# A change to a kernel

A Trainium2 kernel in raw Bass. Each change is traced through the code before it is run; then its result is given, and at the end why.

## The inputs

From the reference program:

~~~python
D_MODEL = 1024
BATCH = 1
SEQ = 512
DEPTH = 1
HEAD_DIM = 64
ROPE_DIM = HEAD_DIM // 4
ROPE_THETA = 500000.0
DIFF_HEADS = 4
DIFF_V_DIM = 2 * HEAD_DIM
NSA_HEADS = 8
NSA_KV_HEADS = 2
NSA_GROUP = NSA_HEADS // NSA_KV_HEADS
N_BRANCH = 3
CMP_BLOCK = 32
CMP_STRIDE = 16
CMP_HIDDEN = 4 * HEAD_DIM
SEL_BLOCK = 64
SEL_TOP_N = 16
WINDOW = 512
D_FF = 2816
Q_BLOCK = 128
SEL_Q_CHUNK = 64
MIX_WIDTH = DIFF_HEADS * DIFF_V_DIM + NSA_HEADS * HEAD_DIM
IN_SIZES = (DIFF_HEADS * 2 * HEAD_DIM, DIFF_HEADS * 2 * HEAD_DIM, DIFF_HEADS * DIFF_V_DIM,
            NSA_HEADS * HEAD_DIM) + (NSA_KV_HEADS * HEAD_DIM,) * 6 + (NSA_HEADS * N_BRANCH,)
IN_WIDTH = sum(IN_SIZES)
EPS = 1e-6
NEG_INF = -1e30
FORCE_SCORE = 1e9
DEPTH_2 = 2
N_MEM = 256
MIX_WIDTH_2 = D_MODEL
MEM_HEADS = 4
MEM_WIDTH = MEM_HEADS * HEAD_DIM
MAIN_WIDTH = MIX_WIDTH_2 - MEM_WIDTH
SB_HEADS = MAIN_WIDTH // HEAD_DIM
CONV_WIDTH = 3
D_FF_2 = -(-8 * D_MODEL // (3 * 256)) * 256
N_A_LAYERS = DEPTH_2 // 2
def setup_inputs(seed=0):
    out = dict(first_inputs(seed))
    for name, value in second_inputs(seed + 1).items():
        if name != "x":
            out[name + "_2"] = value
    return out
def setup_inputs(seed=0):
    import zlib
    import numpy as np
    out = dict(_drawn_inputs(seed))
    spreads = {}
    factors = {'lambda_k1': 8.0,
     'lambda_q2': 8.0,
     'cmp_pe_k': 8.0,
     'mix_norm_2': 3.147,
     'kv_norm_2': 37.273,
     'ffn_norm_2': 4.401,
     'mem_norm_2': 8.0,
     'final_norm_2': 8.23}
    for name, (base, spread) in spreads.items():
        noise = np.random.default_rng([zlib.crc32(name.encode()), seed]).standard_normal(out[name].shape)
        drawn = base * np.exp(spread * noise) if base else spread * noise
        out[name] = jnp.asarray(drawn.astype(out[name].dtype))
    for name, factor in factors.items():
        out[name] = (out[name] * factor).astype(out[name].dtype)
    return out
~~~

## The kernel

This version passes the check below. Parts that the changes do not touch are left out, as marked.

~~~python
from contextlib import ExitStack
import numpy as np
import concourse.bass as bass
from concourse import mybir
P = 128
S = 512
NT = S // P
D = 1024
KC = D // P
FF = 2816
FC = FF // P
M = 256
DH = 64
# ... lines 14 to 16 left out
NCMP = 31
# ... lines 18 to 20 left out
RING = 4
LOADS = RING // 2
PARTS = [("gu0", 2 * FC), ("down0", FC), ("mem0", 4),
         ("proj1", 31), ("out1", 8), ("gu1", 2 * FC), ("down1", FC), ("mem1", 4),
# ... lines 25 to 28 left out
for _name, _n in PARTS:
    U0[_name] = _u
    _u += _n
NUNITS = _u
NLOAD = -(-NUNITS // RING) * RING
GAINS = ["mem", "ff1_pre", "ff1_post", "mix_pre", "mix_post", "ff2_pre", "ff2_post",
         "mixA", "ffnA", "kv", "mixB", "ffnB", "final"]
GCOL = {g: KC * i for i, g in enumerate(GAINS)}
# ... lines 37 to 42 left out
K_ONE, K_NEG, K_TRI, K_ID, K_COS, K_SIN, K_ROW = 0, 128, 256, 384, 512, 1024, 1536
NCONST = K_ROW + 32
B_ID, B_CAUSAL, B_STRICT, B_CMP = 0, 128, 256, 384
NCONSTB = B_CMP + NT * 32
# ... lines 47 to 59 stand in the diff
              + [x for j in range(4) for x in (("dk", j), ("w1k", j))] + [("ks", 0), ("kw", 0), ("dq", 0), ("dq", 1), ("w1v", 0), ("dq", 2), ("w1v", 1), ("dq", 3), ("w1v", 2),
                 ("nq", 0), ("w1v", 3), ("nq", 1), ("nq", 2), ("nq", 3)]),
    "mem1": [("mk", 2), ("mk", 3), ("mv", 2), ("mv", 3)],
    "projA": [("qa", 0), ("qa", 1)] + [x for c in range(6) for x in (("cg", c), ("cu", c), ("cb", c))],
# ... lines 64 to 68 left out
def bank_of(part, n, t):
    slot = n + (len(PROJ["projB"]) if part == "kv" else 0)
    if part not in MEM_BESIDE or slot < 4:
        return dict(slot=slot, bank=n % 4, free=t - 3 if n >= 4 else 0, after=False)
    if part == "kv" and slot >= 16:
        return dict(slot=slot, bank=slot - (14 if slot < 18 else 12), free=0, after=True)
    if slot >= 18:
        return dict(slot=slot, bank=slot - 16, free=0, after=True)
    return dict(slot=slot, bank=slot % 2, free=t - 3 if slot < 6 else t - 1, after=False)
def mem_event(part, slot):
    slots = MEM_SLOTS[MEM_BESIDE[part]] if part in MEM_BESIDE else ()
    return slots.index(slot) if slot in slots else None
OUT_ORDER = {"out1": tuple(range(KC)), "outA": (0, 1, 2, 3, 4, 6, 7, 5), "outB": (6, 7, 0, 1, 2, 3, 4, 5)}
# ... lines 82 to 87 left out
for _part, _units in PROJ.items():
    JOBS[_part] = []
    _n = 0
# ... lines 91 to 148 left out
def number_quads():
    plans, s, q, e, o = {}, 0, 0, 0, 0
    for part in ("mix1", "mixA", "mixB"):
        plans[part] = attention_quads(part)
        for x in plans[part]:
            x["q"], x["e"], x["o"] = q, e, o
            for m, y in enumerate(x["members"]):
# ... lines 156 to 163 left out
ATT, NSTEP = number_quads()
EVENTS = {part: attention_events(qs) for part, qs in ATT.items()}
QUADS = [x for part in ("mix1", "mixA", "mixB") for x in ATT[part]]
# ... lines 167 to 172 stand in the diff
Y_ORDER = {"down0": (5, 6, 7, 0, 1, 2, 3, 4), "down1": (5, 6, 7, 0, 1, 2, 3, 4)}
XBANK = (0, 1, 2, 3, 4, 7, 5, 6)
LASTX = (0, 0, KC - 1, KC - 1)
SIDE = {"ff1": 2, "proj1": 2, "ff2": 3, "projA": 2, "ffnA": 2, "projB": 2, "kv": 2, "ffnB": 2}
SSQ_AT = {"ff1": 3, "proj1": 3, "ff2": 4, "projA": 3, "ffnA": 3, "projB": 3, "ffnB": 3}
# ... lines 178 to 181 left out
def program(nc, xT, memT, wstream, small, consts, constsb, out):
    F, R, BF = mybir.dt.float32, mybir.dt.float32r, mybir.dt.bfloat16
    ALU, ACT, AX = mybir.AluOpType, mybir.ActivationFunctionType, mybir.AxisListType
    ctx = ExitStack()
    with ctx:
        def sb(name, shape, dt=F):
            return ctx.enter_context(nc.sbuf_tensor(name, shape, dt))
        def sem(name):
            return ctx.enter_context(nc.semaphore(name))
        X = sb("X", [P, KC, S])
        XH = sb("XH", [P, KC, S], R)
        XL = sb("XL", [P, KC, S], R)
        W = sb("WORK", [P, FC, S])
        RAW = sb("RAW", [P, RING, D])
        WH = sb("WH", [P, RING, KC, P], R)
        WL = sb("WL", [P, RING, KC, P], R)
        HH = sb("HH", [P, 2, S], R)
        HL = sb("HL", [P, 2, S], R)
        RSTD = sb("RSTD", [P, S])
        LNV = sb("LNV", [P, S])
        SQ = sb("SQ", [P, 2, S])
# ... lines 203 to 207 left out
        PT = sb("PT", [P, 2, S])
        CST = sb("CST", [P, NCONST])
        CSB = sb("CSB", [P, NCONSTB], BF)
# ... lines 211 to 218 left out
        HID = sb("HID", [P, 2, 2, 2 * NCMP])
        KCT = sb("KCT", [P, 32])
        VC = sb("VC", [32, P])
        EPSB = sb("EPSB", [P, 1])
        RSTDM = sb("RSTDM", [P, M])
        LT = sb("LT", [P, 2, S])
        PS = ctx.enter_context(nc.psum_tensor("PS", [P, 8, S], F))
        Q = W
# ... lines 227 to 235 left out
        BH = HH[:, :, :].rearrange("p a b -> p (a b)")[:, 0:16 * 2 * NCMP].rearrange("p (l n) -> p l n", l=16)
        BL = HL[:, :, :].rearrange("p a b -> p (a b)")[:, 0:16 * 2 * NCMP].rearrange("p (l n) -> p l n", l=16)
        BT = PT[:, :, :].rearrange("p a b -> p (a b)")[:, 0:16 * 2 * NCMP]
        ONES, NEGS, TRI = CST[:, K_ONE:K_ONE + P], CST[:, K_NEG:K_NEG + P], CST[:, K_TRI:K_TRI + P]
        IDF = CST[:, K_ID:K_ID + P]
# ... lines 241 to 247 left out
        IDB = CSB[:, B_ID:B_ID + P]
        def split_x(stage, k, cols=S):
# ... lines 250 to 253 left out
        def gain(name, k):
            return SM[:, GCOL[name] + k:GCOL[name] + k + 1]
# ... lines 256 to 268 left out
        sq_ready = sem("sq_ready")
        sq_added = sem("sq_added")
        ssq_done = sem("ssq_done")
        ln_done = sem("ln_done")
        rstd_ready = sem("rstd_ready")
# ... lines 274 to 287 left out
        y_scaled = sem("y_scaled")
# ... lines 289 to 310 left out
        conv_done = sem("conv_done")
        sb_qk, sb_clip, sb_exp, sb_ln = sem("sb_qk"), sem("sb_clip"), sem("sb_exp"), sem("sb_ln")
        sb_l, sb_hi, sb_lo = sem("sb_l"), sem("sb_hi"), sem("sb_lo")
# ... lines 314 to 319 stand in the diff
        SBSTEPS = [(2 * c + r, j) for c in range(6) for j in range(NT - 1, -1, -1) for r in range(2)]
        def y_wait(eng, part, k):
            if part.startswith("out"):
                eng.wait_ge(unit_done, U0[part] + k + 1)
                return
            n = Y_ORDER[part].index(k) if part in Y_ORDER else k
# ... lines 326 to 329 left out
        def x_wait(eng, part, k):
            own = X_ON_DVE[part]
            a = sum(len(X_ON_DVE[p]) for p in POSTS[:POSTS.index(part)])
            if k in own:
                eng.wait_ge(xd_ready, a + own.index(k) + 1)
            else:
                eng.wait_ge(xp_ready, KC * POSTS.index(part) - a + k + 1 - sum(n < k for n in own))
# ... lines 337 to 342 left out
        def _(sp):
            def load_x(j):
                sp.dma_start(X[:, 2 * j:2 * j + 2, :].rearrange("p a b -> p (a b)"),
                             xT[:, 2 * j * S:(2 * j + 2) * S]).then_inc(x_in[j], 16)
            sp.dma_start(SM[:, :], small).then_inc(small_in, 16)
            sp.dma_start(RAW[:, 0, :], wstream[0][:, 0:D]).then_inc(first_in, 16)
            load_x(0)
            sp.dma_start(RAW[:, 1, :], wstream[0][:, D:2 * D]).then_inc(loaded[0], 16)
# ... lines 351 to 353 left out
            sp.dma_start(CST[:, :], consts).then_inc(consts_in, 16)
            for s in range(1, LOADS):
                sp.dma_start(RAW[:, 2 * s:2 * s + 2, :].rearrange("p a b -> p (a b)"),
                             wstream[s]).then_inc(loaded[s], 16)
            sp.dma_start(CSB_IN, constsb).then_inc(consts_in, 16)
            with sp.Fori(1, NLOAD // RING) as i:
                for s in range(LOADS):
                    sp.wait_ge(split_ready, i * RING + (2 * s + 2 - RING))
# ... lines 362 to 369 stand in the diff
        def _(pool):
            def split_unit(v, i=None):
                s = v % RING
# ... lines 373 to 388 left out
            def update_x(part):
                for k in range(KC):
                    if k in X_ON_DVE[part]:
                        continue
                    pool.wait_ge(y_scaled, KC * POSTS.index(part) + k + 1)
                    pool.tensor_tensor(X[:, k, :], X[:, k, :], TMP[:, k % 2, :],
                                       ALU.add).then_inc(xp_ready, 1)
            def low_softplus(a, b):
                for t, (h, j) in list(enumerate(SBSTEPS))[a:b]:
# ... lines 398 to 402 left out
            split_units(0, U0["gu1"] + POOL_X_AT)
            update_x("out1")
            split_units(U0["gu1"] + POOL_X_AT, U0["outB"] + 2)
            low_softplus(0, 8)
# ... lines 407 to 412 stand in the diff
                if v >= NLOAD:
                    return
                n = 16 * (v // RING + 1)
# ... lines 416 to 419 left out
                act.activation(WH[:, v % RING, :, :].rearrange("p a b -> p (a b)"), RAW[:, v % RING, :],
                               ACT.Copy).then_inc(hi_done, 1)
# ... lines 422 to 425 left out
            def round_x(src, gain_name, ready, chunks=range(KC)):
                for k in chunks:
                    ready(k)
                    act.activation(split_x(gain_name, k)[0], src(k), ACT.Copy, scale=gain(gain_name, k)
                                   ).then_inc(xh_ready, 1)
            def squares(name, src, n, ready=None, after=None):
                for k in range(n):
                    if ready:
                        ready(k)
                    if k >= 2:
                        act.wait_ge(sq_added, ADD0[name] + max(k - 2, 1))
                    act.activation(SQ[:, k % 2, :], src(k), ACT.Square).then_inc(sq_ready, 1)
                    if after:
                        after(k)
            def rstd(name, n, bank, dst=None, cols=S):
                act.wait_ge(ssq_done, NIDX[name] + 1)
                ln = LNV[:, :] if dst is None else dst
                act.activation(ln, PS[:, bank, 0:cols], ACT.Ln, bias=EPSB[:, 0:1],
                               scale=1.0 / (n * P)).then_inc(ln_done, 1)
                act.wait_ge(ln_done, NIDX[name] + 1)
                act.activation(RSTD[:, :] if dst is None else dst, ln, ACT.Exp,
                               scale=-0.5).then_inc(rstd_ready, 1)
            def rstd_mem():
                rstd("mem", KC, 6, RSTDM[:, :], M)
            def mem_split(l, n):
# ... lines 451 to 453 left out
                elif 2 <= n < 6:
                    act.wait_ge(mem_in, 16 * (l + 1))
                    for k in (2 * n - 4, 2 * n - 3):
                        act.activation(split_x("mem", k)[0], mem_piece(k), ACT.Copy, scale=gain("mem", k)
# ... lines 458 to 464 stand in the diff
                    if k == KC - 1 and before_last:
                        before_last()
                    ready(k)
# ... lines 468 to 474 stand in the diff
            def pre_norm_mem(name, part, mem):
                n = KC * POSTS_MEM.index(mem)
                def copy_back(k):
                    act.wait_ge(xn_ready, KC * XN["proj1" if mem == "mem0" else "projA"] + k + 1)
                    act.activation(X[:, k, :], PS[:, XBANK[k], :], ACT.Copy).then_inc(xc_done, 1)
                for k in range(KC):
                    if k == 0:
                        refill(mem, 1, 0)
                    if k == 2:
                        refill(mem, 1, 1)
# ... lines 485 to 487 left out
                    act.activation(XH[:, k, :], PS[:, XBANK[k], :], ACT.Copy, scale=gain(name, k)
# ... lines 489 to 491 left out
                    if k in (4, 5):
                        refill(mem, 1, k - 2)
                copy_back(KC - 1)
                squares(name, lambda k: X[:, k, :], KC, lambda k: act.wait_ge(xc_done, n + k + 1))
# ... lines 496 to 498 left out
            def post_norm(name, part):
                def ready(k):
# ... lines 501 to 507 left out
            def post_norm_mem(name, part):
                order = Y_ORDER[part]
                def after(n):
                    if order[n] in YC:
                        act.activation(YC[order[n]], PS[:, order[n], :], ACT.Copy).then_inc(y_copied, 1)
                squares(name, lambda n: PS[:, order[n], :], KC, lambda n: y_wait(act, part, order[n]), after)
# ... lines 514 to 518 left out
            def round_o(chunks, ready):
                for k in chunks:
                    ready(k)
                    act.activation(XH[:, k, :], W[:, k, :], ACT.Copy).then_inc(xh_ready, 1)
            def x_updated(stage):
                return lambda k: act.wait_ge(x_ready, KC * XU[stage] + k + 1)
            def x_normed(part):
                return lambda k: x_wait(act, part, k)
            def xh_left(part, stage):
                def ready(k):
                    n = OUT_ORDER[part].index(k)
                    if n < KC - 1:
                        act.wait_ge(xh_used, (KC - 1) * XH_USERS.index(part) + n + 1)
# ... lines 532 to 535 left out
            def gate_up(l):
                u0 = U0[f"gu{l}"]
                def step(f, slot, i=None):
# ... lines 539 to 546 left out
                    act.activation(SQ[:, slot, :], TMP[:, slot, :], ACT.Silu).then_inc(silu_done, 1)
# ... lines 548 to 555 left out
                for k in range(2):
                    act.wait_ge(h_ready, FC * l + k + 1)
                    act.activation(HH[:, k, :], W[:, k, :], ACT.Copy).then_inc(hk_hi, 1)
                step(FC - 2, 0)
                step(FC - 1, 1)
            def down(l):
# ... lines 562 to 564 left out
                act.activation(XH[:, LASTX[l], :], W[:, FC - 1, :], ACT.Copy).then_inc(last_hi, 1)
# ... lines 566 to 580 left out
            def refill(part, n, off=0):
                for u in range(U0[part] + off, U0[part] + off + n):
                    unit(u)
                    round_unit(u + RING)
# ... lines 585 to 661 left out
            def round_b(kv):
                act.wait_ge(b_tmp, 16 * (kv + 1))
                act.activation(HH[:, :, :].rearrange("p a b -> p (a b)")[:, 0:32 * NCMP], BT,
                               ACT.Copy).then_inc(b_hi, 1)
# ... lines 666 to 669 left out
            def raw_hidden():
                act.activation(Y0[0:2 * NCMP, 0:256], PS[0:2 * NCMP, 6, 0:256], ACT.Copy).then_inc(hid_raw, 1)
            def sb_exp_ln(t):
                e = ESLOT[t % 4][:, 0:S - SBSTEPS[t][1] * P]
                act.wait_ge(sb_clip, t + 1)
                act.activation(e, e, ACT.Exp).then_inc(sb_exp, 1)
                act.wait_ge(sb_exp, t + 1)
                act.activation(e, e, ACT.Ln, bias=1.0).then_inc(sb_ln, 1)
# ... lines 678 to 714 left out
            def next_input(part, closed):
                if part == "projA":
                    chunks = OUT_ORDER["outA"][6:7] if closed else OUT_ORDER["outA"][0:6]
                elif part == "projB":
                    chunks = (KC - 1,) if closed else range(KC - 1)
                else:
                    return
                for k in chunks:
                    if k < KC - 1:
                        act.wait_ge(xh_used, (KC - 1) * XH_USERS.index(part) + k + 1)
                    if part == "projB":
                        act.activation(XH[:, k, :], X[:, k, :], ACT.Copy, scale=gain("kv", k)).then_inc(xh_ready, 1)
                    else:
# ... lines 728 to 731 left out
                        act.activation(XH[:, k, :], W[:, k, :], ACT.Copy).then_inc(xh_ready, 1)
# ... lines 733 to 738 left out
            round_x(lambda k: X[:, k, :], "ff1_pre", x_loaded, range(2))
            round_unit(1)
            pre_norm("ff1_pre", x_loaded, chunks=range(2, KC), middle=lambda: (round_unit(2), round_unit(3)))
            act.wait_ge(lam_sum, 1)
            act.activation(LAM[:, 2:4], PS[:, 6, 0:2], ACT.Exp).then_inc(lam_exp, 1)
            act.activation(SUMS[:, :, :].rearrange("p a b -> p (a b)"), CST[:, K_NEG:K_NEG + 2 * P],
                           ACT.Copy).then_inc(sums_ready, 1)
# ... lines 746 to 752 left out
            act.wait_ge(cmp_done, 1)
            act.activation(KCT[:, 0:NCMP], PS[:, 6, 0:NCMP], ACT.Copy).then_inc(cmp_taken, 1)
            act.activation(VC[0:NCMP, :], PS[0:NCMP, 7, 0:P], ACT.Copy).then_inc(cmp_taken, 1)
# ... lines 756 to 762 stand in the diff
            post_norm_mem("ff2_post", "down1")
            pre_norm_mem("mixA", "down1", "mem1")
            project("projA")
            round_o((5,), lambda k: act.wait_ge(conv_done, k + 1))
            refill("outA", KC - 1)
            pre_norm("ffnA", xh_left("outA", "mixA"))
# ... lines 769 to 771 left out
            pre_norm("mixB", x_updated("ffnA"), lambda: refill("down2", 2, FC - 2))
# ... lines 773 to 775 left out
            def sb_weights(t):
# ... lines 777 to 780 left out
                act.activation(ASLOT[t % 4][:, 0:w], PS[:, t % SBANKS, 0:w], ACT.Exp).then_inc(sb_a, 1)
# ... lines 782 to 786 left out
            round_o(OUT_ORDER["outB"], lambda k: act.wait_ge(sb_o, k + 1) if k < 6 else
                    act.wait_ge(o_taken, 10 + k - 5))
            refill("outB", KC - 1)
            pre_norm("ffnB", xh_left("outB", "mixB"))
# ... lines 791 to 799 stand in the diff
                pe.matmul(o, wh, xh, start=start, stop=False)
                pe.matmul(o, wh, xl, start=False, stop=False)
                return pe.matmul(o, wl, xh, start=False, stop=stop)
            def have(u, i=None):
                pe.wait_ge(split_ready, u + 1 if i is None else i * RING + (u + 1))
            def features(u, bank, stage, cols=S, first=False, i=None, release=False):
                have(u, i)
                for k in range(KC):
                    if first:
                        pe.wait_ge(xn_ready, KC * XN[stage] + k + 1)
                    mm = three(PS[:, bank, 0:cols], WH[:, u % RING, k, :], WL[:, u % RING, k, :],
                               *split_x(stage, k, cols), k == 0, k == KC - 1)
                    if release and k < KC - 1:
                        mm.then_inc(xh_used, 1)
                mm.then_inc(unit_done, 1)
            def side_by_side(units, stage, alone=0, join=0, copied=None):
                steps = [(k, units[0]) for k in range(alone)] + [(k, x) for x in units[1:] for k in range(alone)]
                steps += [(k, x) for k in range(alone, KC) for x in units]
                for n, (k, (u, bank)) in enumerate(steps):
                    if k == 0 or n == 0:
                        if (u, bank) == units[0] and not alone:
                            for v, _ in units:
                                have(v)
                        elif alone:
# ... lines 824 to 831 stand in the diff
                        pe.wait_ge(xn_ready, KC * XN[stage] + k + 1)
                    mm = three(PS[:, bank, :], WH[:, u % RING, k, :], WL[:, u % RING, k, :],
                               *split_x(stage, k), k == 0, k == KC - 1)
                    if k == KC - 1:
                        mm.then_inc(unit_done, 1)
            def mem_units(part, norm):
                copied = 3 * POSTS_MEM.index(part)
                if part == "mem0":
                    pe.wait_ge(y_copied, 2)
                    pe.wait_ge(mem_sum, 1)
                    pe.matmul(PS[:, 6, 0:M], ONES, MEM_ACC, start=True, stop=True).then_inc(ssq_done, 1)
                for j, x in enumerate(JOBS[part]):
# ... lines 844 to 849 left out
                    if j == 2 and part == "mem0":
                        pe.wait_ge(ln_done, NIDX["mem"] + 1)
                    for k in range(KC):
                        mm = three(PS[:, 5 + j // 2, (j % 2) * M:(j % 2 + 1) * M], WH[:, u % RING, k, :],
# ... lines 854 to 857 left out
                    mm.then_inc(unit_done, 1)
            def ssq(name, bank):
                if name.startswith("sub"):
# ... lines 861 to 873 stand in the diff
                u0 = U0[f"gu{l}"]
                n = SIDE[stage]
                side_by_side([(u0 + j, j) for j in range(n)], stage, 2 if stage == "ff1" else 0)
                for j in range(n, 4):
                    if j == SSQ_AT[stage]:
# ... lines 879 to 881 left out
                        if l == 0:
                            pe.wait_ge(lam_prod, 1)
                            pe.matmul(PS[:, 6, 0:2], ONES, LAM[:, 0:2], start=True, stop=True).then_inc(lam_sum, 1)
# ... lines 885 to 897 left out
            def down(l):
                u0 = U0[f"down{l}"]
                def step(k, order=range(KC), i=None):
# ... lines 901 to 904 left out
                    for c in order:
                        if k == 0 and c == 0:
                            pe.wait_ge(gu_free, FC * (l + 1))
                        mm = three(PS[:, c, :], WH[:, u % RING, c, :], WL[:, u % RING, c, :],
                                   HH[:, k % 2, :], HL[:, k % 2, :], k == 0, False)
                    mm.then_inc(unit_done, 1)
# ... lines 911 to 920 left out
                for c in range(KC + LAG_C):
                    for k, n in ((FC - 2, c), (FC - 1, c - LAG_C)):
# ... lines 923 to 933 left out
                        mm = three(PS[:, bank, :], WH[:, (u0 + k) % RING, bank, :],
                                   WL[:, (u0 + k) % RING, bank, :], hi, lo, False, k == FC - 1)
                        if n == KC - 1:
                            mm.then_inc(unit_done, 1)
                        elif k == FC - 1:
                            mm.then_inc(y_done, 1)
            def flip(x):
# ... lines 941 to 947 left out
                for t in range(2 if x["kind"] == "mv" else NT):
                    mm = pe.transpose(PS[:, flip_bank(x), t * P:(t + 1) * P], turned_in[:, t * P:(t + 1) * P], IDF)
                mm.then_inc(flipped, 1)
            def compress(x):
                kv, t, u = int(x["kind"] == "w1v"), x["j"], x["u"]
                have(u)
                if t == 0:
# ... lines 955 to 957 left out
                    else:
                        pe.wait_ge(rstd_ready, NIDX["mix_pre"] + 1)
                for n in range(4):
# ... lines 961 to 966 left out
                    mm = pe.matmul(o, BH[:, l, :], wl, start=False, stop=l == 15)
                mm.then_inc(unit_done, 1)
            def hidden_turned(kv):
                pe.wait_ge(hid_raw, kv + 1)
                for hc in range(2):
                    mm = pe.transpose(PS[:, 7, hc * DH:hc * DH + 2 * NCMP],
# ... lines 973 to 986 left out
            def sb_tail(t):
# ... lines 988 to 991 left out
                for n in range(NT - j):
                    col, width, m = n * P, w - n * P, SUMS[:, 1 if n == 0 else 0, :]
                    for part in (XH, XL):
                        mm = pe.matmul(bank[:, col:w], m, part[:, (t - 2 * n) % 8, sb_cols(t - 2 * n, width)], start=False,
# ... lines 996 to 1072 left out
            def two_scores(part, ys):
# ... lines 1074 to 1078 left out
                for y in ys:
# ... lines 1080 to 1089 left out
                    mm = pe.matmul(PS[:, score_bank(y), 0:n], Q[r, c, i * P:(i + 1) * P], k, start=True,
# ... lines 1091 to 1095 left out
                for y in ys:
                    i = y["tile"]
                    if kind == "cmp":
                        mm = pe.matmul(PS[:, y["s"] % 4, 0:n], IDB, CSB[:, B_CMP + 32 * i:B_CMP + 32 * i + n],
                                       start=False, stop=True)
                    else:
                        mm = pe.matmul(PS[:, y["s"] % 4, n - P:n], IDB, CSB[:, B_CAUSAL:B_CAUSAL + P],
# ... lines 1103 to 1115 left out
            def transposes(x, b):
# ... lines 1117 to 1121 left out
                for y in x["members"]:
# ... lines 1123 to 1129 left out
                    mm = pe.transpose(PS[0:kp, 4 + e % 2, n * P:(n + 1) * P], src[:, b * P:b * P + kp], IDF)
                mm.then_inc(tr_done, 1)
            def values(part, x, b):
# ... lines 1133 to 1137 left out
                if x["o"] == 5:
                    pe.wait_ge(ln_done, NIDX["sub3"] + 1)
# ... lines 1140 to 1148 left out
                for g in range(2):
# ... lines 1150 to 1159 left out
                    mm = pe.matmul(o, v, PT[0:kp, e % 2, g * w:(g + 1) * w], start=start, stop=stop,
                                   skip_group_check=True)
                mm.then_inc(pv_done, 1)
            def attention(part):
                events, turns = EVENTS[part]
                for k in range(len(events) + 4):
# ... lines 1166 to 1171 left out
                    if part == "mix1" and k < len(events) and events[k]["last"] and 1 <= events[k]["t"] - SUB_AT <= 4:
                        h = events[k]["t"] - SUB_AT - 1
                        pe.wait_ge(o_taken, 4)
                        if h:
                            pe.wait_ge(ln_done, NIDX["sub0"] + h)
# ... lines 1177 to 1185 left out
            def output(part, stage):
                order = OUT_ORDER[part]
                for units in ((0, 1), (2,), (3,), (4,), (5,), (6,), (7,)):
                    for j in units:
                        have(U0[part] + j)
                    for n, k in enumerate(order):
# ... lines 1192 to 1194 left out
                        for j in units:
                            u = U0[part] + j
                            mm = three(PS[:, j, :], WH[:, u % RING, k, :], WL[:, u % RING, k, :],
                                       XH[:, k, :], XL[:, k, :], n == 0, n == KC - 1)
                            if n == KC - 1:
                                mm.then_inc(unit_done, 1)
                            elif part != "out1" and j == KC - 1:
                                mm.then_inc(xh_used, 1)
# ... lines 1203 to 1213 left out
            for g in range(NG):
                n = slice(g * NCMP, (g + 1) * NCMP)
                for hc in range(2):
                    mm = pe.matmul(PS[0:NCMP, 7, g * DH:(g + 1) * DH], HID[:, 1, hc, n], w2[:, 1, hc, :],
                                   start=hc == 0, stop=hc == 1)
            mm.then_inc(cmp_done, 1)
            pe.wait_ge(turned, FLIPS[JOBS["proj1"][8]["f"]]["c"])
            pe.wait_ge(masks_ready, 1)
# ... lines 1222 to 1227 stand in the diff
            project("projA", "projA", "mixA")
            output("outA", "outA")
            gate_up(2, "ffnA")
# ... lines 1231 to 1251 left out
            gate_up(3, "ffnB")
            down(3)
            ssq("final", 0)
        @block.vector
        def _(dve):
# ... lines 1257 to 1261 left out
            def low(stage, name, k, src):
                dve.wait_ge(xh_ready, KC * XN[stage] + k + 1)
                hi, lo = split_x(stage, k)
                dve.scalar_tensor_tensor(lo, src, gain(name, k), hi.bitcast(F),
# ... lines 1266 to 1272 stand in the diff
                        dve.wait_ge(sq_added, ADD0[name] + k - 1)
                    dve.tensor_tensor(ACC[:, :], SQ[:, 0, :] if k == 1 else ACC[:, :],
                                      SQ[:, k % 2, :], ALU.add).then_inc(sq_added, 1)
            def low_o(stage, chunks):
                for k in chunks:
                    dve.wait_ge(xh_ready, KC * XN[stage] + OUT_ORDER[stage].index(k) + 1)
                    dve.tensor_tensor(XL[:, k, :], W[:, k, :], XH[:, k, :].bitcast(F),
                                      ALU.subtract).then_inc(xn_ready, 1)
            def gate_up(l):
                u0 = U0[f"gu{l}"]
                dve.wait_ge(rstd_ready, NIDX[PRE[l]] + 1)
                def step(f, i=None):
# ... lines 1285 to 1290 left out
                    dve.tensor_tensor(TMP[:, s, :], RSTD[:, :], PS[:, bank, :], ALU.mult).then_inc(g_scaled, 1)
                    dve.wait_ge(unit_done, u + 1)
                    dve.tensor_tensor(Y0[:, :], RSTD[:, :], PS[:, bank + 1, :], ALU.mult).then_inc(gu_free, 1)
                    dve.wait_ge(gu_free, n)
                    dve.wait_ge(silu_done, n)
                    dve.tensor_tensor(h, SQ[:, s, :], Y0[:, :], ALU.mult).then_inc(h_ready, 1)
# ... lines 1297 to 1332 left out
            def post(name, part, stage, nxt):
# ... lines 1334 to 1336 left out
                dve.wait_ge(rstd_ready, NIDX[name] + 1)
                n = KC * POSTS.index(part)
                for k in range(KC + 2):
                    if k < KC:
                        if k >= 2:
                            x_wait(dve, part, k - 2)
                        dve.scalar_tensor_tensor(TMP[:, k % 2, :], PS[:, k, :] if k else Y0[:, :], gain(name, k),
                                                 RSTD[:, :], ALU.mult, ALU.mult).then_inc(y_scaled, 1)
                        if k in X_ON_DVE[part]:
# ... lines 1346 to 1352 stand in the diff
                add_squares(name)
                dve.wait_ge(rstd_ready, NIDX[name] + 1)
                n = KC * POSTS.index(part)
                for k in range(KC + 1):
                    if k < KC:
                        y, bank = PS[:, k, :], PS[:, XBANK[k], :]
                        if k in YC:
                            dve.wait_ge(y_copied, 3 * POSTS_MEM.index(mem) + k - 4)
                            y = YC[k]
                        dve.scalar_tensor_tensor(bank, y, gain(name, k), RSTD[:, :],
                                                 ALU.mult, ALU.mult).then_inc(y_scaled, 1)
                        dve.wait_ge(y_scaled, n + k + 1)
                        dve.tensor_tensor(bank, X[:, k, :], bank, ALU.add).then_inc(xd_ready, 1)
# ... lines 1366 to 1371 left out
            def take_mem(x, j, last):
                dve.wait_ge(rstd_ready, NIDX["mem"] + 1)
                dve.wait_ge(unit_done, last["u"] + 1)
                dst = MK[:, x["j"] // 2, x["j"] % 2, :] if x["kind"] == "mk" else MEM_V[x["j"] % 2]
                dve.tensor_tensor(dst, RSTDM[:, :], PS[:, 5 + j // 2, (j % 2) * M:(j % 2 + 1) * M],
                                  ALU.mult).then_inc(taken, 1)
            def add_y(part, stage, nxt):
                for k in range(KC + 1):
                    if k < KC:
                        y_wait(dve, part, k)
                        dve.tensor_tensor(X[:, k, :], X[:, k, :], PS[:, k, :], ALU.add).then_inc(x_ready, 1)
# ... lines 1383 to 1412 left out
            def conv_take(x, bank):
                c, rs = x["j"], RSTD[:, :]
                dst = {"cg": W[:, 12 + c % 2, :], "cu": TMP[:, 0, :], "cb": TMP[:, 1, :]}[x["kind"]]
                dve.tensor_tensor(dst, rs, bank, ALU.mult).then_inc(taken, 1)
            def conv(x):
# ... lines 1418 to 1428 left out
                elif x["kind"] == "cb":
                    dve.wait_ge(taken, x["t"] + 1)
                    dve.tensor_tensor(W[:, c, :], TMP[:, 0, :], TMP[:, 1, :], ALU.mult).then_inc(conv_done, 1)
# ... lines 1432 to 1547 left out
            def scale(y):
# ... lines 1549 to 1598 left out
            def low_tile(n):
                i = TILE_ORDER[n]
                dve.wait_ge(xh_ready, KC * XN["out1"] + 4 + n + 1)
                dve.tensor_tensor(XL[:, 4:8, i * P:(i + 1) * P], W[:, 4:8, i * P:(i + 1) * P],
                                  XH[:, 4:8, i * P:(i + 1) * P].bitcast(F), ALU.subtract).then_inc(xn_ready, 1)
            def finish_heads(t):
# ... lines 1605 to 1608 left out
                if 0 <= h < 4:
                    dve.wait_ge(rstd_ready, NIDX[f"sub{h}"] + 1)
                    chain(dve.scalar_tensor_tensor(W[:, h, :], W[:, h, :], SM[:, C_SUB:C_SUB + 1], RSTD[:, :],
                                                   ALU.mult, ALU.mult))
                    dve.tensor_scalar(W[:, h, :], W[:, h, :], 1.0 - LAMBDA_INIT, None,
                                      ALU.mult).then_inc(sub_ready, 1)
                if t - 4 in TILE_END:
                    low_tile(TILE_END[t - 4])
            dve.memset(EPSB[:, :], EPS).then_inc(eps_set, 1)
            dve.wait_ge(small_in, 16)
            dve.tensor_tensor(LAM[:, 0:2], SM[:, C_LAM:C_LAM + 2], SM[:, C_LAM + 2:C_LAM + 4],
                              ALU.mult).then_inc(lam_prod, 1)
# ... lines 1621 to 1627 left out
            dve.tensor_copy(CSB[:, :], CSB_IN).then_inc(masks_ready, 1)
# ... lines 1629 to 1638 left out
            chain(dve.tensor_tensor(g0, g0, CST[:, K_ROW:K_ROW + 32].rearrange("p (t h) -> p t h", t=NT),
                                    ALU.mult))
            attention("mix1")
            low_tile(NT - 1)
            post("mix_post", "out1", "ff2", "ff2_pre")
# ... lines 1644 to 1659 left out
            add_y("outB", "ffnB", "ffnB")
            gate_up(3)
            down(3)
# ... lines 1663 to 1670 stand in the diff
MEM_BY = {"proj1": "mem0", "projA": "mem1"}
def column_units(w):
    n = w.shape[1] // P
# ... lines 1674 to 1768 left out
~~~

## The check

Each version is built for the chip and then run in the instruction-level simulator with its race detector on. The run must end, and the outputs must be finite and agree with the reference within bounds. A version can fail by a data race, a semaphore race, a deadlock, NaN or inf, wrong values, a read of memory that it has not written, or a refusal by the build. The simulator fills memory that was never written with NaN and refuses most reads of bytes that still belong to an earlier tile.

## Change 1, to the kernel above

~~~diff
--- before.py
+++ after.py
@@ -47,13 +47,13 @@
 NORMS = [("ff1_pre", KC), ("mem", 0), ("ff1_post", KC), ("mix_pre", KC),
          ("sub0", 1), ("sub1", 1), ("sub2", 1), ("sub3", 1), ("mix_post", KC), ("ff2_pre", KC),
          ("ff2_post", KC), ("mixA", KC), ("ffnA", KC), ("mixB", KC), ("ffnB", KC), ("final", KC)]
-LAST_ALONE = ("mix_post", "final")
+LAST_ALONE = {"mix_post": 1, "final": 2}
 NIDX, SQ0, ADD0 = {}, {}, {}
 _q = _a = 0
 for _i, (_name, _n) in enumerate(NORMS):
     NIDX[_name], SQ0[_name], ADD0[_name] = _i, _q, _a
     _q += _n
-    _a += max(_n - 1, 0) - (_name in LAST_ALONE)
+    _a += max(_n - 1, 0) - LAST_ALONE.get(_name, 0)
 PROJ = {
     "mem0": [("mk", 0), ("mk", 1), ("mv", 0), ("mv", 1)],
     "proj1": ([("kc", 0), ("vc", 0)] + [("dv", j) for j in range(4)] + [("vs", 0), ("vw", 0), ("gl", 0)]
@@ -167,6 +167,9 @@
 SUB_AT = 6
 TILE_END = {t: n for n, t in enumerate(t for t, x in enumerate(ATT["mix1"]) if x["end"] and t >= 4)}
 LAG_C = 2
+ON_POOL = (0, 1)
+STORE_ORDER = (2, 3, 0, 4, 5, 1, 6, 7)
+WARM = 12
 HID_TURN = [("kw", 0), ("nq", 2)]
 POOL_X_AT = 3
 X_ON_DVE = {"down0": tuple(range(KC)), "out1": (0,), "down1": tuple(range(KC))}
@@ -314,6 +317,7 @@
         sb_tri, sb_a, sb_pv, sb_o = sem("sb_tri"), sem("sb_a"), sem("sb_pv"), sem("sb_o")
         sums_ready = sem("sums_ready")
         out_ready, stored = sem("out_ready"), sem("stored")
+        out_gained, out_root, out_pool = sem("out_gained"), sem("out_root"), sem("out_pool")
         def sb_cols(t, width):
             at = (t // 8 % 2) * (P, 2 * P, 0, 0)[t % 8 // 2]
             return slice(at, at + width)
@@ -362,8 +366,11 @@
                     sp.dma_start(RAW[:, 2 * s:2 * s + 2, :].rearrange("p a b -> p (a b)"),
                                  wstream[bass.ds(i * LOADS + s, 1)].rearrange("o p n -> (o p) n")
                                  ).then_inc(loaded[s], 16)
-            for k in range(KC):
-                sp.wait_ge(out_ready, k + 1)
+            for n, k in enumerate(STORE_ORDER):
+                if k in ON_POOL:
+                    sp.wait_ge(out_pool, k + 1)
+                else:
+                    sp.wait_ge(out_ready, k - len(ON_POOL) + 1)
                 sp.dma_start(out[:, k, :], W[:, k, :]).then_inc(stored, 16)
             sp.wait_ge(stored, 16 * KC)
         @block.gpsimd
@@ -407,6 +414,10 @@
             split_units(U0["outB"] + 2, U0["outB"] + RING)
             low_softplus(8, len(SBSTEPS))
             split_units(U0["outB"] + RING, NLOAD)
+            pool.wait_ge(out_root, 1)
+            for k in ON_POOL:
+                pool.wait_ge(out_gained, k + 1)
+                pool.tensor_tensor(W[:, k, :], W[:, k, :], RSTD[:, :], ALU.mult).then_inc(out_pool, 1)
         @block.scalar
         def _(act):
             def round_unit(v, i=None):
@@ -458,7 +469,7 @@
                                        ).then_inc(xh_ready, 1)
                 elif n == 6 and l == 0:
                     act.activation(MEM_SQ, MEM_IN, ACT.Square).then_inc(mem_sq, 1)
-            def pre_norm(name, ready, before_last=None, chunks=range(KC), middle=None, late=None, after=None):
+            def pre_norm(name, ready, before_last=None, chunks=range(KC), middle=None, late=None):
                 def x(k):
                     return X[:, k, :]
                 def wait(k):
@@ -468,7 +479,7 @@
                 round_x(x, name, wait, chunks)
                 if middle:
                     middle()
-                squares(name, x, KC, after=after)
+                squares(name, x, KC)
                 if late:
                     late()
                 rstd(name, KC, 7)
@@ -756,7 +767,7 @@
             attention("mix1")
             split_tile(NT - 1)
             post_norm("mix_post", "out1")
-            pre_norm("ff2_pre", x_normed("out1"), after=lambda k: refill("gu1", 1, k // 2) if k in (1, 3) else None)
+            pre_norm("ff2_pre", x_normed("out1"), late=lambda: refill("gu1", 2))
             gate_up(1)
             down(1)
             tables()
@@ -791,9 +802,17 @@
             gate_up(3)
             down(3)
             tables()
-            squares("final", lambda k: X[:, k, :], KC, x_updated("ffnB"))
+            def gained(k):
+                if k - 3 in ON_POOL:
+                    act.activation(W[:, k - 3, :], X[:, k - 3, :], ACT.Copy, scale=gain("final", k - 3)
+                                   ).then_inc(out_gained, 1)
+            squares("final", lambda k: X[:, k, :], KC, x_updated("ffnB"), gained)
             refill("down3", 2, FC - 2)
-            rstd("final", KC, 0)
+            act.wait_ge(ssq_done, NIDX["final"] + 1)
+            act.activation(LNV[:, :], PS[:, 0, :], ACT.Ln, bias=EPSB[:, 0:1], scale=1.0 / D).then_inc(ln_done, 1)
+            act.wait_ge(ln_done, NIDX["final"] + 1)
+            act.activation(PS[:, 1, :], LNV[:, :], ACT.Exp, scale=-0.5).then_inc(rstd_ready, 1)
+            act.activation(RSTD[:, :], LNV[:, :], ACT.Exp, scale=-0.5).then_inc(out_root, 1)
         @block.tensor
         def _(pe):
             def three(o, wh, wl, xh, xl, start, stop):
@@ -824,8 +843,8 @@
                             have(u)
                     if k == 0 and join and (u, bank) == units[1]:
                         pe.wait_ge(taken, join)
-                    if k == 0 and stage == "ff2" and bank == 2:
-                        pe.wait_ge(y_scaled, KC * POSTS.index("out1") + 3)
+                    if k == 0 and stage == "ff2" and bank:
+                        pe.wait_ge(y_scaled, KC * POSTS.index("out1") + bank + 1)
                     if k == 0 and copied is not None:
                         pe.wait_ge(xc_done, copied + bank + 1)
                     if (u, bank) == units[0]:
@@ -861,13 +880,14 @@
                     pe.wait_ge(sq_ready, SQ0[name] + 1)
                     src = SQ[:, 0, :]
                 else:
-                    pe.wait_ge(sq_added, ADD0[name] + KC - 1 - (name in LAST_ALONE))
+                    pe.wait_ge(sq_added, ADD0[name] + KC - 1 - LAST_ALONE.get(name, 0))
                     src = ACC[:, :]
                 if name in LAST_ALONE:
                     pe.matmul(PS[:, bank, :], ONES, src, start=True, stop=False)
-                    pe.wait_ge(sq_ready, SQ0[name] + KC)
-                    pe.matmul(PS[:, bank, :], ONES, SQ[:, (KC - 1) % 2, :], start=False,
-                              stop=True).then_inc(ssq_done, 1)
+                    for k in range(KC - LAST_ALONE[name], KC):
+                        pe.wait_ge(sq_ready, SQ0[name] + k + 1)
+                        mm = pe.matmul(PS[:, bank, :], ONES, SQ[:, k % 2, :], start=False, stop=k == KC - 1)
+                    mm.then_inc(ssq_done, 1)
                     return
                 pe.matmul(PS[:, bank, :], ONES, src, start=True, stop=True).then_inc(ssq_done, 1)
             def gate_up(l, stage):
@@ -1222,6 +1242,9 @@
             attention("mix1")
             output("out1", "out1")
             ssq("mix_post", 0)
+            pe.wait_ge(ln_done, NIDX["mix_post"] + 1)
+            for _ in range(WARM):
+                pe.matmul(PS[:, 0, :], IDB, CSB[:, 0:S], start=True, stop=True)
             gate_up(1, "ff2")
             down(1)
             mem_units("mem1", "ff2_post")
@@ -1266,7 +1289,7 @@
                                          ALU.mult, ALU.subtract).then_inc(xn_ready, 1)
             def add_squares(name, chunks=range(1, KC)):
                 for k in chunks:
-                    if k == KC - 1 and name in LAST_ALONE:
+                    if k >= KC - LAST_ALONE.get(name, 0):
                         continue
                     dve.wait_ge(sq_ready, SQ0[name] + k + 1)
                     if k >= 2:
@@ -1346,7 +1369,7 @@
                             dve.wait_ge(y_scaled, n + k + 1)
                             dve.tensor_tensor(X[:, k, :], X[:, k, :], TMP[:, k % 2, :],
                                               ALU.add).then_inc(xd_ready, 1)
-                    if k == 1 or k >= 3:
+                    if k == 0 or k >= 3:
                         low(stage, nxt, max(k - 2, 0), X[:, max(k - 2, 0), :])
                 add_squares(nxt)
             def post_mem(name, part, stage, nxt, mem):
@@ -1663,8 +1686,9 @@
             add_y("down3", None, "final")
             dve.wait_ge(rstd_ready, NIDX["final"] + 1)
             for k in range(KC):
-                dve.scalar_tensor_tensor(W[:, k, :], X[:, k, :], gain("final", k), RSTD[:, :],
-                                         ALU.mult, ALU.mult).then_inc(out_ready, 1)
+                if k not in ON_POOL:
+                    dve.scalar_tensor_tensor(W[:, k, :], X[:, k, :], gain("final", k), PS[:, 1, :],
+                                             ALU.mult, ALU.mult).then_inc(out_ready, 1)
 PRE = ["ff1_pre", "ff2_pre", "ffnA", "ffnB"]
 POSTS = ["down0", "out1", "down1"]
 POSTS_MEM = ["mem0", "mem1"]
~~~

### Trace

1. The hunks, in order.
 - `LAST_ALONE` becomes a dict (mix_post 1, final 2), which feeds `ADD0`.
 - `ON_POOL`, `STORE_ORDER` and `WARM` are added.
 - Three semaphores are added: `out_gained`, `out_root`, `out_pool`.
 - SP's final stores are reordered and take two kinds of wait.
 - Pool ends with two multiplies into `W[:, 0..1, :]`.
 - `pre_norm` loses `after`, and the ff2_pre refill of gu1 moves into `late`.
 - ACT's final part adds `gained`, a hand-written root into PS bank 1, and a second root into `RSTD`.
 - `side_by_side` waits on `y_scaled` for banks 1 and 2.
 - `ssq` sums the last n squares separately.
 - PE gets 12 warm matmuls into bank 0.
 - `add_squares` skips the last n chunks.
 - `post` does `low` of chunk 0 at k = 0.
 - DVE's final loop covers chunks 2 to 7 and reads PS bank 1.

2. Square counting for "final". ADD0 now grows by 7-2=5 there, and final is the last norm, so no later base moves. mix_post still subtracts 1. `if k >= KC - LAST_ALONE.get(name, 0)` skips k=6,7 for final, k=7 for mix_post, and nothing for the others. DVE adds k=1..5, making five increments, and PE waits for `ADD0 + 8 - 1 - 2`, also five. The counts agree.

3. Can ACT overwrite a square still in use? Square k=6 goes to slot 0 and waits ADD0+4, the add of k=4, which was slot 0's last reader. Square k=7 goes to slot 1 and waits ADD0+5, the add of k=5. PE then waits `sq_ready` SQ0+7 and SQ0+8 and reads slots 0 and 1. No ACT square follows final. For mix_post the loop gives k=7 alone, as before. The next squares (ff2_pre) follow ACT's own `ssq_done` wait, which the last matmul raises through `mm.then_inc(ssq_done, 1)`. Both slots are safe.

4. `post`, used for out1. Trip k=0: TMP[0] is written and y_scaled becomes n+1; DVE waits on it, adds into X chunk 0, and raises xd_ready because `X_ON_DVE["out1"] = (0,)`. Then `low(..., 0)` waits for the first xh_ready of this stage. Does ACT depend on a later DVE trip? ACT's `round_x` needs only `x_wait` of chunk 0, the xd_ready just raised, so there is no cycle. k=1 writes TMP[1] and does no low. k=2 waits for chunk 0 and rewrites TMP[0]. k=3 waits for chunk 1 through xp_ready, rewrites TMP[1], and does low of chunk 1. k=9 does chunk 7. All eight chunks occur once, in order, so the xn_ready counts hold.

5. Does early xn_ready let PE overwrite a bank DVE still reads? Formerly chunk 0's low came after the k=1 scale, which covered bank 1. Now it comes before, so bank 1 needs its own wait. `if k == 0 and stage == "ff2" and bank:` waits for 8+2 on bank 1 and 8+3 on bank 2, exactly the scales of those banks. Bank 0 is read as `Y0`, not from PSUM. Bank 3 and later come after side_by_side has waited for all eight xn_ready, raised after all eight scales. ACT's reads for the mix_post squares precede the sum, which PE itself issued. That race is closed by the widened condition. PE stalls there on DVE's k=1 and k=2 scales, which need only chunk 0's update and ACT's rounding of chunk 0, so no loop forms.

6. Warm matmuls. `IDB` is 128 columns of `CSB`, and `CSB[:, 0:S]` is 512 columns; NCONSTB = 384+4*32 = 512, so the slice is in bounds. DVE's `tensor_copy(CSB...)` raises masks_ready, on which PE waited before mix1. Bank 0 holds the mix_post sum, whose reader is ACT's Ln; `pe.wait_ge(ln_done, NIDX["mix_post"] + 1)` is raised by that Ln. Ln needs ssq_done, issued by PE before this wait, so it ends. gate_up's first matmul on bank 0 has start=True, and the Trainium skill's PSUM page says matmuls start and complete in program order and that first_mm overwrites. The warm data never reaches a result. A 512-column fp32 output fits one bank.

7. The gu1 refill. Before, units gu1 and gu1+1 were retired after squares k=1 and k=3; now `refill("gu1", 2)` does both after the squares and before `rstd`. Can it deadlock? The refill depends on PE finishing those units in side_by_side, which needs xn_ready up to chunk 7. Those lows precede `add_squares` on DVE, and ACT's rounds precede its squares. PE needs only units gu1 to gu1+3 up to its printed loop's end, all rounded earlier in the ring of four. The exact place of ssq ff2_pre lies in unprinted lines, but SSQ_AT 4 puts it at that point, not behind a unit this refill would have to supply earlier than before. Pool's `update_x` stands after gu1+2 and needs none of the moved rounds (gu1+4, gu1+5). The count of refills is unchanged.

8. `gained`. k=3 writes W chunk 0 and k=4 writes W chunk 1, from X chunks 0 and 1. ACT has then passed x_ready for chunks 3 and 4, hence for 0 and 1 on the DVE queue. Are W[:,0..1] still read? They hold gate-up results, split into HH and HL at the start of down(3). PE consumed those splits before y was complete, and x_ready follows y. The write is ordered behind the old reads.

9. Final root. Ln reads bank 0 after ssq_done, with 1/D = 1/(8*128), the old scale. Exp writes fp32 to PS bank 1; the Trainium skill's PSUM page allows 4-byte ScalarE writes. Bank 1's last reader was DVE's `add_y`, passed through x_ready, which ACT awaited for all eight chunks; PE's later work is on bank 0 only. `rstd_ready` reaches 16 = NIDX+1. The second Exp writes `RSTD`, whose last DVE readers are in gate_up(3), long ordered. It reads LNV behind the same ln_done wait.

10. DVE's final op takes X (SBUF) and `PS[:, 1, :]`: one PSUM tensor input, legal. No other engine touches bank 1 by then, and the second Exp touches SBUF only.

11. Pool tail. `tensor_tensor` has SBUF operands only. `out_root` covers RSTD and `out_gained` k+1 = 1, 2 covers chunks 0, 1. Could Pool be stuck in split_units? Its remaining rounds come from ACT's `down(3)`, before ACT's root. No cycle.

12. Stores. Order 2,3,0,4,5,1,6,7 names every chunk once. out_ready counts k-2+1 = 1..6 match DVE's loop; out_pool 1, 2 match Pool's. The closing wait remains 128.

13. The riskiest new access is PE's write to bank 1 in ff2 after the earlier chunk-0 low; the `y_scaled` wait with `bank + 1` closes it. The bank 1 reuse in the final norm is covered by x_ready. Nothing traced is left open, so the forecast is that the check is met, with the unprinted lines as the residual risk.

Verdict before the run: it passes the check (chance of passing: 88 in 100).

### Result

The version passed the check. It also gave the right result on a Trainium2 chip.

## Why change 1 passed

A near version failed with a data race:

~~~text
PsumBankConflict: PSUM bank conflict (core 0): PE WRITE(PS) and the earlier DVE READ(PS) both use PSUM bank 1, partitions 0-31, and nothing orders them: the earlier instruction is DVE instruction #568 and engine PE is only synchronized with DVE instructions through #567.
[cut]
~~~

From that version to this one (the hunks that bear on the fault; 6 others are left out):

~~~diff
--- before.py
+++ after.py
@@ -826,6 +844,6 @@
                     if k == 0 and join and (u, bank) == units[1]:
                         pe.wait_ge(taken, join)
-                    if k == 0 and stage == "ff2" and bank == 2:
-                        pe.wait_ge(y_scaled, KC * POSTS.index("out1") + 3)
+                    if k == 0 and stage == "ff2" and bank:
+                        pe.wait_ge(y_scaled, KC * POSTS.index("out1") + bank + 1)
                     if k == 0 and copied is not None:
                         pe.wait_ge(xc_done, copied + bank + 1)
~~~

The tightest place is `post` for out1. With `if k == 0 or k >= 3`, `low` of chunk 0 raises the stage's first `xn_ready` before the k=1 scale has read `PS[:, 1, :]`. PE's first ff2 matmul into bank 1 is therefore no longer ordered by that count. The kernel before the change had `if k == 1 or k >= 3`: chunk 0's `low` came after the k=1 scale, so `xn_ready` covered bank 1 and only bank 2 needed a wait.

The near version has the early `low` (no hunk given as bearing on the fault changes it) but still the condition `bank == 2`. Its message fits: PE is synchronized with DVE through #567, likely `low` of chunk 0, while the bank 1 reader is #568, likely the k=1 scale. The message names engines, bank and ids, not source lines.

Here `stage == "ff2" and bank` makes PE wait for `y_scaled` 8+1+1 = 10 before bank 1 and 11 before bank 2, the scales that read them. Those scales need only chunk 0's update and ACT's rounding of chunk 0, so no cycle forms.

The rule comes from the message and the Trainium skill's PSUM page: two engines on one bank and quadrant must be ordered, because the hardware does not arbitrate. The reported chip run gave the right result.

The trace in hindsight. The forecast was right, and step 5 decided it: it saw that `xn_ready` no longer covered bank 1 and recounted the waits, 8+2 and 8+3. Step 8 is false where it says "split into HH and HL at the start of down(3)": ACT's printed copies of chunks 0 and 1 into `HH` stand in `gate_up`, before `step(FC - 2, 0)`. Its ordering conclusion does not depend on this.

Step 7's "SSQ_AT 4 puts it at that point" is a guess: j in the printed loop stops at 3, and the sum's place is left out. Step 11's "remaining rounds come from" `down(3)` rests on left-out part counts and `split_units`. The pass settles both doubts for the simulator, namely a stall at the moved refill and a stuck Pool tail.

To carry over. When a consumer's ready signal is raised earlier in a producer's loop, list every PSUM bank read that the old position ordered by the way, and check that each still has a wait before the other engine overwrites that bank.
